# A change to a kernel

A Trainium2 kernel in raw Bass. Each change is traced through the code before it is run; then its result is given, and at the end why.

## The inputs

From the reference program:

~~~python
D_MODEL = 2048
BATCH = 1
SEQ = 256
DEPTH = 1
NUM_MIXERS = 2
EPS = 1e-6
ATT_HEAD_DIM = 64
ATT_Q_HEADS = D_MODEL // ATT_HEAD_DIM
ATT_KV_HEADS = ATT_Q_HEADS // 8
ATT_GROUP = ATT_Q_HEADS // ATT_KV_HEADS
WINDOW = 128
ATT_BLOCK = WINDOW
ROPE_THETA = 10000.0
QKV_WIDTH = (ATT_Q_HEADS + 2 * ATT_KV_HEADS) * ATT_HEAD_DIM
SSM_D_INNER = 2 * D_MODEL
SSM_HEAD_DIM = 64
SSM_HEADS = SSM_D_INNER // SSM_HEAD_DIM
SSM_GROUPS = 8
SSM_HEADS_PER_GROUP = SSM_HEADS // SSM_GROUPS
SSM_STATE = 128
SSM_CONV = 4
SSM_CHUNK = 256
SSM_CONV_DIM = SSM_D_INNER + 2 * SSM_GROUPS * SSM_STATE
SSM_IN_WIDTH = SSM_D_INNER + SSM_CONV_DIM + SSM_HEADS
SSM_NORM_GROUP = SSM_D_INNER // SSM_GROUPS
D_FF = -(-(8 * D_MODEL) // (3 * 256)) * 256
N_ATTN_LAYERS = (DEPTH + NUM_MIXERS - 1) // NUM_MIXERS
N_SSM_LAYERS = DEPTH // NUM_MIXERS
DEPTH_2 = 2
CHUNK = 64
N_A_LAYERS = DEPTH_2 // 2
N_B_LAYERS = DEPTH_2 - N_A_LAYERS
A_INNER = 2 * D_MODEL
A_HEADS = 8
A_DV = A_INNER // A_HEADS
def setup_inputs(seed=0):
    out = dict(first_inputs(seed))
    for name, value in second_inputs(seed + 1).items():
        if name != "x":
            out[name + "_2"] = value
    return out
def setup_inputs(seed=0):
    import zlib
    import numpy as np
    out = dict(_drawn_inputs(seed))
    spreads = {}
    factors = {'mixer_norm': 8.0,
     'ffn_norm': 5.032,
     'attn_q_norm': 8.0,
     'attn_k_norm': 8.0,
     'attn_sinks': 21.608,
     'g_post_2': 23.848,
     'a_conv_b_2': 64.0,
     'a_g_head_2': 31.608,
     'kv_ada_b_2': 17.595,
     'kv_g_2': 37.927,
     'ada_b_2': 6.431,
     'g_pre_2': 5.75,
     'a_conv_w_2': 3.17,
     'b_rel_2': 4.819}
    for name, (base, spread) in spreads.items():
        noise = np.random.default_rng([zlib.crc32(name.encode()), seed]).standard_normal(out[name].shape)
        drawn = base * np.exp(spread * noise) if base else spread * noise
        out[name] = jnp.asarray(drawn.astype(out[name].dtype))
    for name, factor in factors.items():
        out[name] = (out[name] * factor).astype(out[name].dtype)
    return out
~~~

## The kernel

This version passes the check below. Parts that the changes do not touch are left out, as marked.

~~~python
from contextlib import ExitStack
import numpy as np
import concourse.bass as bass
from concourse import mybir
F32 = mybir.dt.float32
F32R = mybir.dt.float32r
BF16 = mybir.dt.bfloat16
I32 = mybir.dt.int32
ALU = mybir.AluOpType
ACT = mybir.ActivationFunctionType
AX = mybir.AxisListType
D = 2048
# ... lines 13 to 25 left out
NROW = 208
# ... lines 27 to 29 left out
YT_ATT, YT_FFN, YT_MIX, YT_KV, YT_BAND = 0, (12, 20, 28), (34, 42), 50, 58
PAIRS = [(0, 0, 4), (1, 0, 2), (1, 2, 2)]
# ... lines 32 to 39 left out
    def wait_ge(self, sem, value):
        if value > self.met.get(id(sem), 0):
            self.met[id(sem)] = value
            self.engine.wait_ge(sem, value)
# ... lines 44 to 55 left out
def ticks(n):
    for _ in range(n):
        yield
# ... lines 59 to 120 left out
class Plan:
    def __init__(self, stream):
        self.stream = stream
        self.slot = {}
# ... lines 125 to 129 left out
        for i, (kind, what, _) in enumerate(stream):
            n[kind] += 1
            self.count[i] = n[kind]
            if kind == "G" or (kind == "A" and what[2] == 7):
# ... lines 134 to 136 left out
                self.slot[i] = slots
                slots += 1
        self.slots = slots
        self.lower = []
        self.batch = []
        p = gs = 0
        for g in range(slots):
            lo = p
            while p < len(stream) and (gs <= g + (LOOK if g >= 8 else 0) or p not in self.slot):
                gs += p in self.slot
# ... lines 147 to 149 left out
        for g in range(slots):
            lo = p
            while p < len(stream) and (gs <= g + (LOOK if g >= 64 else LOOK - 1 if g >= 8 else 0) or p not in self.slot):
                gs += p in self.slot
                p += 1
            self.lower.append(range(lo, p))
def score(plan):
    at = {"g": 0, "chunk": 0, "rows": 0}
    def half(g, name, k, j, par, first, last, need, ts, end):
        return ("half", g, j, name, 2 * k + j, par, first and j == 0, last and j == 1, need, ts, end if j else None)
    def unit(name, k, par, first, last, need):
# ... lines 161 to 164 left out
        yield ("slot", g)
        for j in range(2):
            yield half(g, name, k, j, par, first, last, need(2 * k + j, 1), (0, 1), "unit")
            if j == 1:
                at["g"] += 1
            yield ("tick",)
# ... lines 171 to 177 stand in the diff
                if j == 0:
                    yield from mid.get(n, ())
            yield ("tick",)
            yield from after.get(n, ())
        at["g"] += 4 * t
# ... lines 183 to 186 left out
    def banks(ver):
        return lambda kt, t: ver + (POS[4 * t + kt // 4] if kt < 8 else kt // 2 + 1)
    def done(kt, t):
        return 0
    def chunk(name, need=done, nk=8, after={}, k0=0):
        par = at["chunk"] % 2
        at["chunk"] += 1
        for k in range(k0, nk):
            yield from unit(name, k, par, k == 0, k == nk - 1, need)
            yield from after.get(k, ())
    def outproj(name, need, nk, out, cut=(), tail=2, after=({}, {}), split=None):
        pars = [at["chunk"] % 2, (at["chunk"] + 1) % 2]
        at["chunk"] += 2
        n0 = nk - tail
        edges = (0,) + cut + (n0,)
        for a, b in zip(edges, edges[1:]):
            for c in (0, 1):
                for k in range(a, b):
                    yield from unit(name, k, pars[c], k == 0, False, need)
        for c in (0, 1):
            for k in range(n0, nk):
                yield from unit(name, k, pars[c], False, k == nk - 1, need)
            yield ("out", out, c, pars[c], at["g"], (0, 1))
        for c in (2, 3):
            par = at["chunk"] % 2
            if c == 3 and split:
                at["chunk"] += 1
# ... lines 214 to 219 stand in the diff
                                 lambda: ("out", out, c, par, at["g"], (1,)))
            else:
                yield from chunk(name, need, nk, after[c - 2])
                yield ("out", out, c, par, at["g"], (0, 1))
    def norm_2(second_rows, second_out):
        g = at["g"]
        yield ("mean_x", 2, 0)
        yield ("upper", g + 1)
        yield ("upper", g + 2)
        yield ("scaled", 2, 0)
        yield ("scaled", 2, 1)
        yield from second_rows(mid={2: [("turned", 2, 0)]}, after={2: [("turned", 2, 1)]})
        yield ("shifted", 2, 0)
        yield ("upper_T", 2, 0)
        yield ("lower", g + 1)
        yield ("lower_T", 2, 0)
        yield ("shifted", 2, 1)
        yield ("upper_T", 2, 1)
        yield ("upper", g + 3)
        yield ("lower", g + 2)
        yield second_out()
# ... lines 241 to 252 stand in the diff
        yield ("mean_x", 3, 0)
# ... lines 254 to 298 stand in the diff
        yield ("gated", 1, 0, par)
        for c in range(4):
            yield ("post", 1, 0, c)
        yield from second_rows()
        yield second_out()
        yield ("mean_y", 1, 1)
        yield ("gated", 1, 1, par)
        for c in range(4):
            yield ("post", 1, 1, c)
    def last():
        return (at["chunk"] - 1) % 2, at["g"]
    yield ("turn", 0, 0, 0)
    after = {k: [("turn", 0, k + 1, 0)] for k in range(7)}
    after[2].append(("start", "rotary"))
    after[7] = [("square_in", 0)]
    yield from chunk("X", pairs(0), after=after)
    yield ("start", "kv") + last()
    for g in range(4):
        yield from chunk("X", after={1: [("square_in", 1)], 3: [("square_in", 2)], 4: [("square_in", 3)],
# ... lines 318 to 322 left out
    yield from outproj("Y", steps(YT_ATT), 8, "wo", cut=(4, 6), tail=1,
                       after=({1: turn[0:1], 3: turn[1:2], 5: turn[2:3], 7: turn[3:4]},
                              {2: turn[4:5], 5: turn[5:6]}))
    after = {1: [("stats", 1)] + turn[6:7], 2: turn[7:8]}
    need = pairs(8)
    for gi, (f0, n) in enumerate(FFN_GROUPS):
# ... lines 329 to 331 left out
        for f in range(n):
            yield from chunk("X", need, after=after)
            need, after = done, {}
            ends = [last()]
            yield ("start", "ffn", f0 + f, f, YT_FFN[gi], ends, free)
            yield from chunk("X")
            ends.append(last())
        yield from outproj("Y", pairs(YT_FFN[gi]), 2 * n, "down%d" % gi, split=norm_2 if gi == 2 else None)
    free = at["g"]
    for h in range(8):
# ... lines 342 to 348 stand in the diff
            if c == 0:
                yield ("start", "mix", h, ends, free)
        if h % 4 == 3:
            yield from outproj("Y", pairs(YT_MIX[h // 4]), 8, "aout%d" % (h // 4), split=norm_3 if h == 7 else None)
            free = at["g"]
# ... lines 354 to 360 stand in the diff
        yield from chunk("Y")
        yield ("start", "values", j) + last()
    free = at["g"]
    yield ("band_begin", at["g"])
    for j in range(4):
        yield from chunk("X", pairs(24) if j == 0 else done)
        for _ in range(4 if j else 0):
            yield ("tick",)
        yield ("start", "band", j, free) + last()
        yield from chunk("X")
        yield ("start", "gate_z", j) + last()
    yield from outproj("Y", pairs(YT_BAND), 8, "bout", split=last_rows)
def attention_steps(qready, at):
    begun = []
    k = 0
    while len(begun) < 12 or k <= begun[-1] + STEP_END:
        P = len(begun)
        if P < 12 and (not begun or k >= begun[-1] + (5 if P < 10 else 4)) and (P // 3, PAIRS[P % 3][0]) in qready:
            begun.append(k)
        for P, k0 in enumerate(begun):
            if k - k0 in at:
                at[k - k0](P)
# ... lines 383 to 395 left out
    pv(3)
STAT = {k: i + 1 for i, k in enumerate([0, 1, (2, 0), (2, 1), ("y0", 0), (3, 0), ("y0", 1), (3, 1), ("y1", 0), ("y1", 1)])}
SQUARES = {(2, 0): 19, (2, 1): 20, ("y0", 0): 27, (3, 0): 30, ("y0", 1): 31, (3, 1): 35, ("y1", 0): 42, ("y1", 1): 43}
ORDER = (0, 1, 4, 5, 2, 6, 3, 7)
# ... lines 400 to 406 stand in the diff
N_CONST = 10
TWO_PI = 2.0 * np.pi
MAGIC = 1.5 * 2.0 ** 23
def turn_parts():
    parts, rest = [], TWO_PI
    for bits in (5, 13, 21):
        q = float(np.floor(rest * 2.0 ** bits) / 2.0 ** bits)
        parts.append(q)
        rest -= q
    return parts + [float(np.float32(rest))]
TURN = turn_parts()
def build(nc, A, out):
    ctx = ExitStack()
    with ctx:
# ... lines 421 to 427 left out
        XTH = sb("XTH", [128, 16, 256], F32R)
        XTL = sb("XTL", [128, 16, 256], F32R)
        YTH = sb("YTH", [128, 16, 256], F32R)
        YTL = sb("YTL", [128, 16, 256], F32R)
        X = sb("X", [128, 2, 2048])
        YA = sb("YA", [128, 2, 2048])
        GG = sb("GG", [128, 2048])
# ... lines 435 to 449 left out
        PS = [ctx.enter_context(nc.psum_tensor(f"PS{i}", [128, 512], F32)) for i in range(8)]
        Gb = [[PS[0], PS[1]], [PS[2], PS[3]]]
# ... lines 452 to 457 left out
        s_cols, s_rows, s_pos, s_wg, s_z, s_out = (sem(f"s_{n}") for n in ("cols", "rows", "pos", "wg", "z", "out"))
# ... lines 459 to 461 left out
        s_const, s_rm, s_rst, s_v = (sem(f"s_{n}") for n in ("const", "rm", "rst", "v"))
        s_xh, s_xt, s_yh, s_yt = (sem(f"s_{n}") for n in ("xh", "xt", "yh", "yt"))
        s_ats, s_atv, s_raw, s_a2, s_rows_t = (sem(f"s_{n}") for n in ("ats", "atv", "raw", "a2", "rows_t"))
# ... lines 465 to 469 left out
        s_add, s_sq, s_sg, s_mid, s_ya, s_post = (sem(f"s_{n}") for n in ("add", "sq", "sg", "mid", "ya", "post"))
# ... lines 471 to 490 left out
        rows = ar(8368, NROW)
        posi = AR[:, 4418:4420].bitcast(I32)
        SCR = [acc.rearrange("p a k -> p (a k)"), ZG.rearrange("p a k -> p (a k)")]
        XN = ar(0, 4, 2, 512)
# ... lines 495 to 504 left out
        QS = ar(3072, 2, 512)
# ... lines 506 to 515 left out
        def weights_of(P):
            _, (t, _, n) = P // 3, PAIRS[P % 3]
# ... lines 518 to 544 left out
        Ut = YA[:, 0, 0:128]
        GS = YA[0:16, 0, 128:384]
        KT = YA[:, :, :].rearrange("p a (h k) -> p (a h) k", k=256)
# ... lines 548 to 558 left out
        def pieces(n, i, b, xs_):
            s, m = (POS[i] - 1) % 4, 512 // KTS[i]
            sc, sh = (COLS[VSC0], COLS[VSH0]) if n == 2 else (COLS[VSCK], COLS[VSHK])
            k0 = 4 * (i % 4) if i < 8 else 2 * (i - 8)
            return [(b[:, m * (x - xs_[0]):m * (x - xs_[0]) + m], AT[:, s, m * x:m * x + m],
                     mods[:, sc, k0 + x:k0 + x + 1], mods[:, sh, k0 + x:k0 + x + 1]) for x in xs_]
# ... lines 565 to 571 left out
        def tensor_program(e):
            w = Waits(e)
            tasks = Tasks()
            gfree = [[None, None], [None, None]]
            filled = [0] * 4
            freed = [None] * 4
            busy = [False] * 4
            since = [0] * 4
            turn_no = [0]
            def take(key, counted=True):
                i = min((k for k in range(4) if not busy[k]), key=lambda k: since[k])
                busy[i] = True
                if freed[i]:
                    w.wait_ge(*freed[i])
                filled[i] += counted
                TB[key] = (i, filled[i])
                return Tb[i], s_tf[i]
            def give(key, sem, value):
                i = TB[key][0]
                busy[i] = False
                turn_no[0] += 1
                since[i] = turn_no[0]
                freed[i] = (sem, value)
# ... lines 595 to 599 left out
            def turn_x(n, k):
                if n == 0:
                    return
                b, full = take(("norm", n, k))
                w.wait_ge(s_const, N_CONST)
                w.wait_ge(s_add, 2 * (k // 2) + 2)
                four_turns(b, lambda j, t: X[:, t, 256 * k + 128 * j:256 * k + 128 * j + 128], full)
                give(("norm", n, k), s_xt, 8 * n + k + 1)
            def turned(n, i):
                t, c = (i // 4, i % 4) if i < 8 else (1, (i - 8) // 2)
                w.wait_ge(s_xn, 8 * (n - 2) + NTH[4 * t + c])
                for key, xs_ in banks_of(n, i):
                    b, full = take(key)
                    for m, x in enumerate(xs_):
                        if i < 8:
                            o = e.transpose(b[:, 128 * m:128 * m + 128], XN[:, c, t, 128 * x:128 * x + 128], ident[:])
                            continue
                        f = 256 * (i % 2) + 128 * x
                        for r in range(2):
                            o = e.transpose(b[:, 256 * m + 128 * r:256 * m + 128 * r + 128], XN[:, c, r, f:f + 128],
                                            ident[:])
                    o.then_inc(full, 1)
                for key, _ in banks_of(n, i):
                    if n == 2:
                        give(key, s_xh, 16 + POS[i])
                    else:
                        give(key, s_raw, POS[i])
            def kv(par, g):
                gfree[par] = [(s_v1, 1), (s_v1, 2)]
                yield from ticks(16)
                for t in range(2):
                    b, full = take(("kd", t))
# ... lines 632 to 638 left out
            def attn_q(g, par, _):
                gfree[par] = [(s_qr, 2 * g + 1), (s_qr, 2 * g + 2)]
                yield from ticks(4)
                for t in range(2):
                    b, full = take(("q", g, t))
# ... lines 644 to 651 left out
            def attn_all():
                def score_(P):
                    g, (t, j0, n) = P // 3, PAIRS[P % 3]
                    k = 128 * (1 + t)
                    banks = [take(("s", P, a)) for a in range(2)]
# ... lines 657 to 666 left out
                def turn(P):
                    t, _, n = PAIRS[P % 3]
# ... lines 669 to 678 left out
                def pv(P):
                    g, (t, j0, n) = P // 3, PAIRS[P % 3]
                    b, _ = take(("o", P), False)
# ... lines 682 to 691 left out
            def ffn(f, slot, ver, ends, free):
# ... lines 693 to 699 left out
                for half in range(2):
                    b, full = take(("mid", f, half))
                    w.wait_ge(s_mid, 2 * f + 2)
                    four_turns(b, lambda j, t: MID[:, t, 128 * (2 * half + j):128 * (2 * half + j) + 128], full)
                    give(("mid", f, half), s_yt, ver + 2 * slot + half + 1)
                    yield
            def gates(_):
                b, full = take("gate")
# ... lines 708 to 722 left out
                b, full = take("gate_t")
# ... lines 724 to 730 left out
                b, full = take("gate_sum")
# ... lines 732 to 738 left out
                yield
                b, full = take("gate_c")
                w.wait_ge(s_gate, 6)
                for t in range(2):
# ... lines 743 to 749 stand in the diff
                    i = e.transpose(b[:, 8 * t:8 * t + 8], MM[:, 128 * t:128 * t + 128], ident[0:8, 0:8])
                i.then_inc(full, 1)
                give("gate_m", s_gate, 9)
                yield
            def mix(h, ends, free):
# ... lines 755 to 758 left out
                for half in range(2):
                    b, full = take(("qkT", h, half))
# ... lines 761 to 766 left out
                b, full = take(("decay", h))
# ... lines 768 to 775 left out
                b, full = take(("qk", h))
# ... lines 777 to 785 left out
                b, full = take(("den", h))
# ... lines 787 to 794 left out
                b, full = take(("num", h, 0))
                e.matmul(b[:, :], PM[:, 0:128], VV[:, 0], start=True, stop=True).then_inc(full, 1)
                yield
                b, full = take(("num", h, 1))
# ... lines 799 to 808 left out
                for half in range(2):
                    b, full = take(("mixT", h, half))
# ... lines 811 to 814 left out
            def to_T(key, n):
                yield from ticks(4)
                for half in range(2):
# ... lines 818 to 821 left out
                    give((key, n, half), s_kq, 2 * n + half + 1)
                    yield
            def keys(j, par, _):
                gfree[par] = [(s_qc0, j + 1), (s_qc1, j + 1)]
                yield from to_T("kT", j)
            def values(j, par, _):
# ... lines 828 to 832 left out
            def gate_z(j, par, _):
# ... lines 834 to 836 left out
            def band(j, free, par, _):
                gfree[par] = [(s_qc0, 4 + j + 1), (s_qc1, 4 + j + 1)]
                yield from to_T("qT", 4 + j)
                def score_(hh):
                    h, n = 4 * j + hh, 4 * j + hh
                    b, full = take(("bs", n))
# ... lines 843 to 846 left out
                def turn(hh):
                    n = 4 * j + hh
                    b, full = take(("bp", n))
# ... lines 850 to 854 left out
                def pv(hh):
                    n = 4 * j + hh
                    b, full = take(("bo", n))
# ... lines 858 to 868 left out
                for half in range(2):
                    b, full = take(("bT", j, half))
# ... lines 871 to 875 left out
            def out(what, c, par, _, ts):
                for t in ts:
                    if what in ("aout0", "aout1", "bout"):
                        n = ("aout0", "aout1", "bout").index(what)
                        gfree[par][t] = (s_ya, 8 * n + 2 * c + t + 1)
                    else:
                        added[0] += 1
                        gfree[par][t] = (s_add, added[0])
            n_warm = [0]
            def warm(n):
                n_warm[0] += 1
                b, _ = take(("warm", n_warm[0]), False)
                w.wait_ge(s_const, 2)
                for _ in range(n):
                    e.matmul(b[:, :].rearrange("p (a k) -> p a k", k=128), ones[:],
                             ones[:].unsqueeze(1).to_broadcast([128, 4, 128]), start=True, stop=True)
                give(("warm", n_warm[0]), s_const, 2)
            def fold(g):
                v, c = plan.folds[g]
                b, _ = take(("fold", v, c), False)
                w.wait_ge(s_hi, g + 1)
                w.wait_ge(s_lo, g + 1)
                w.wait_ge(s_const, N_CONST)
# ... lines 899 to 904 left out
            kinds = {"kv": kv, "attn_q": attn_q, "attn_all": attn_all, "ffn": ffn, "gates": gates, "mix": mix,
                     "keys": keys, "values": values, "band": band, "gate_z": gate_z}
            warm(18)
            for what, *a in score(plan):
# ... lines 909 to 913 left out
                elif what in ("slot", "ready"):
# ... lines 915 to 917 left out
                elif what == "half":
                    g, j, name, kt, par, first, last, need, ts, end = a
                    TH, TL = (XTH, XTL) if name == "X" else (YTH, YTL)
# ... lines 921 to 924 left out
                    if need:
                        w.wait_ge(s_xt if name == "X" else s_yt, need)
                    for t in ts:
                        p, x, y = Gb[par][t][:, :], TH[:, kt, 128 * t:128 * t + 128], TL[:, kt, 128 * t:128 * t + 128]
# ... lines 929 to 935 left out
                elif what == "turned":
                    turned(*a)
                elif what == "warm":
                    warm(*a)
# ... lines 940 to 943 left out
        def scalar_program(e):
            w = Waits(e)
            tasks = Tasks()
            def full(key):
                i, n = TB[key]
                w.wait_ge(s_tf[i], n)
                return Tb[i]
            def filled(key):
# ... lines 952 to 979 left out
            def shifted(n, i):
                if not BY_ACT[n, i]:
                    return
                key, xs_ = banks_of(n, i)[0]
                b = full(key)
                w.wait_ge(s_sum, 2 if n == 2 else 4)
                if POS[i] > 4:
                    w.wait_ge(*((s_xt, 16 + POS[i] - 4) if n == 2 else (s_yt, YT_KV + POS[i] - 4)))
# ... lines 988 to 990 left out
            def raw(i):
                w.wait_ge(s_sum, 6)
                if i < 8:
                    t, c = i // 4, i % 4
                    dst = RAW[c][:, :, 128 * t:128 * t + 128]
                else:
                    dst = RAW[(i - 8) // 2][:, 2 * (i % 2):2 * (i % 2) + 2]
                m = 512 // KTS[i]
                for key, xs_ in banks_of(3, i):
                    b = full(key)
                    o = e.activation(dst[:, xs_[0]:xs_[-1] + 1],
                                     b[:, 0:m * len(xs_)].rearrange("p (a k) -> p a k", k=m), ACT.Copy)
                o.then_inc(s_raw, 1)
            def upper_T(n, i):
# ... lines 1005 to 1008 left out
                Y, done = (XTH, s_xh) if n == 2 else (YTH, s_yh)
                e.activation(operand(Y, i), shifted_of(i), ACT.Copy).then_inc(done, 1)
# ... lines 1011 to 1031 left out
            def kv(par, g):
                w.wait_ge(s_unit, g)
                for t in range(2):
                    e.activation(SQ2[:, 256 * t:256 * t + 256], Gb[par][t][:, 0:256], ACT.Square).then_inc(s_hsq, 1)
# ... lines 1036 to 1043 left out
            def attn_q(g, par, unit):
# ... lines 1045 to 1047 left out
                head_squares(Gb[par][1][:, :], 2 + 2 * g + 1)
# ... lines 1049 to 1084 left out
            def ffn(f, slot, ver, ends, free):
# ... lines 1086 to 1089 left out
                for t in range(2):
                    e.activation(SGT[:, t], Gb[ends[0][0]][t][:, :], ACT.Silu, scale=rst[:, t:t + 1]).then_inc(s_sg, 1)
                yield from ticks(21)
                for half in range(2):
                    s = 4 * slot + 2 * half
                    w.wait_ge(s_unit, free)
                    halves_T(("mid", f, half), (s, s + 1), None, None)
# ... lines 1097 to 1101 left out
            def gates(_):
                yield from ticks(11)
                b = full("gate")
                e.activation(GS, b[0:16, 0:256], ACT.Copy).then_inc(s_gact, 1)
                yield from ticks(2)
                w.wait_ge(s_gate, 3)
# ... lines 1108 to 1114 stand in the diff
            def mix(h, ends, free):
                at = lambda k, hh=h: NMV * hh + MV[k]
                w.wait_ge(s_unit, ends[0][1])
                if h:
                    w.wait_ge(*filled(("qkT", h - 1, 1)))
                e.activation(QK[:, 0], Gb[ends[0][0]][0][:, :], ACT.Copy).then_inc(s_mixa, 1)
# ... lines 1121 to 1135 left out
                e.activation(VV[:, 0], Gb[ends[1][0]][0][:, :], ACT.Copy).then_inc(s_mixa, 1)
# ... lines 1137 to 1148 left out
                for t in range(2):
                    e.activation(G1[:, t], Gb[ends[2][0]][t][:, :], ACT.Sigmoid).then_inc(s_mixa, 1)
                yield from ticks(16)
                w.wait_ge(s_unit, ends[3][1])
                e.activation(SG[:, 0:512], Gb[ends[3][0]][0][:, :], ACT.Sigmoid)
                e.activation(SG[:, 512:1024], Gb[ends[3][0]][1][:, :], ACT.Sigmoid).then_inc(s_mixa, 1)
# ... lines 1155 to 1161 left out
            def to_T(key, n, dst):
# ... lines 1163 to 1165 left out
                for half in range(2):
                    b = full((key, n, half))
# ... lines 1168 to 1174 left out
            def qc(n, par, g):
# ... lines 1176 to 1178 left out
                e.activation(QC[:, 0], Gb[par][0][:, :], ACT.Copy).then_inc(s_qc0, 1)
# ... lines 1180 to 1182 left out
            def values(j, par, g):
                w.wait_ge(s_unit, g)
                e.activation(V2[:, 0, 512 * j:512 * j + 512], Gb[par][0][:, :], ACT.Copy).then_inc(s_v20, 1)
                yield
            zdone = {}
            def gate_z(j, par, g):
# ... lines 1189 to 1192 left out
                for t in range(2):
                    e.activation(ZG[:, t], Gb[par][t][:, :], ACT.Silu).then_inc(s_z2, 1)
# ... lines 1195 to 1224 left out
            def out(what, c, par, g, ts):
                for t in ts:
# ... lines 1227 to 1229 left out
                    elif what in ("aout1", "bout"):
                        n = ("aout0", "aout1", "bout").index(what)
                        w.wait_ge(s_ya, 8 * n + 2 * c + t + 1)
# ... lines 1233 to 1238 left out
            def batch(g):
                for i in plan.batch[g]:
                    kind, what, _ = stream[i]
# ... lines 1242 to 1258 left out
            w.wait_ge(s_const, 5)
# ... lines 1260 to 1288 left out
        def vector_program(e):
# ... lines 1290 to 1298 left out
            def step(i):
                n_v[0] += 1
                i.then_inc(s_v, 1)
            def settle():
                w.wait_ge(s_v, n_v[0])
# ... lines 1304 to 1341 left out
            def scaled(n, i):
# ... lines 1343 to 1347 left out
            def shifted(n, i):
                if (n, i) not in AT_DVE:
                    return
                key, xs_ = banks_of(n, i)[-1]
                b = full(key)
                w.wait_ge(s_sum, 2 if n == 2 else 4)
                if POS[i] > 4:
                    w.wait_ge(*((s_xt, 16 + POS[i] - 4) if n == 2 else (s_yt, YT_KV + POS[i] - 4)))
# ... lines 1356 to 1358 left out
            def lower_T(n, i):
# ... lines 1360 to 1445 left out
            def kv(par, g):
# ... lines 1447 to 1462 left out
                for t in range(2):
                    turned = QS[:, t, 0:256]
# ... lines 1465 to 1475 left out
            def attn_q(g, par, unit):
                w.wait_ge(s_unit, unit)
                def turned(t):
# ... lines 1479 to 1485 left out
                    rope(Gb[par][t][:, :], 8, CGq, SGq, t, QS[:, t], number + 1).then_inc(s_q, 1)
# ... lines 1487 to 1499 left out
            def attn_all():
                def score_(P):
# ... lines 1502 to 1504 left out
                    w.wait_ge(s_const, N_CONST)
# ... lines 1506 to 1519 left out
                def scale(P):
# ... lines 1521 to 1523 left out
                    step(e.reciprocal(pair(u, 11, j0, n), pair(u, 7, j0, n)))
                    settle()
# ... lines 1526 to 1528 left out
                def pv(P):
                    g, (t, j0, n) = P // 3, PAIRS[P % 3]
                    b = Tb[TB["o", P][0]]
                    h, l = (Y[:, 4 * g + j0:4 * g + j0 + n, 128 * t:128 * t + 128] for Y in (YTH, YTL))
# ... lines 1533 to 1537 left out
            def ffn(f, slot, ver, ends, free):
                yield from ticks(16)
                par, g = ends[1]
                for t in range(2):
                    w.wait_ge(s_sg, 2 * f + t + 1)
                    w.wait_ge(s_unit, g)
                    if f:
                        w.wait_ge(*filled(("mid", f - 1, 1)))
                    e.scalar_tensor_tensor(out=MID[:, t], in0=Gb[par][t][:, :], scalar=rst[:, t:t + 1],
                                           in1=SGT[:, t], op0=ALU.mult, op1=ALU.mult).then_inc(s_mid, 1)
                yield from ticks(5)
                for half in range(2):
                    s = 4 * slot + 2 * half
                    lows_Y(("mid", f, half), (s, s + 1), None)
# ... lines 1552 to 1556 left out
            def gates(_):
# ... lines 1558 to 1560 left out
                e.tensor_tensor(gat, b[:, 0:32].rearrange("p (t c) -> p t c", t=2),
                                rows[:, RG:RG + 16].unsqueeze(1).to_broadcast([128, 2, 16]),
# ... lines 1563 to 1571 left out
                e.tensor_copy(gB, b[:, 0:16].rearrange("p (t c) -> p t c", t=2)).then_inc(s_gate, 1)
                w.wait_ge(s_gate, 5)
                e.tensor_tensor(gc, gat[:, :, 0:8], gB, ALU.subtract).then_inc(s_gate, 1)
                yield from ticks(2)
                b = full("gate_c")
# ... lines 1577 to 1583 stand in the diff
            def mix(h, ends, free):
                at = lambda k, hh=h: NMV * hh + MV[k]
                ata = lambda k: NMA * h + MA[k]
                par, g = ends[0]
                w.wait_ge(s_unit, g)
                if h:
                    w.wait_ge(*filled(("qkT", h - 1, 1)))
                e.tensor_copy(QK[:, 1], Gb[par][1][:, :]).then_inc(s_mix, 1)
                def conv(half, j):
# ... lines 1593 to 1596 left out
                    step(e.tensor_scalar(o, u, wt[3], cols[:, CCB + wcol:CCB + wcol + 1], ALU.mult, ALU.add))
                    for s in (1, 2, 3):
                        settle()
                        i = e.scalar_tensor_tensor(out=o[:, s:256], in0=u[:, 0:256 - s], scalar=wt[3 - s],
                                                   in1=o[:, s:256], op0=ALU.mult, op1=ALU.add)
                        if s < 3 or j == 0:
                            step(i)
# ... lines 1604 to 1629 left out
                e.tensor_copy(VV[:, 1], Gb[par][1][:, :]).then_inc(s_mix, 1)
# ... lines 1631 to 1634 left out
                step(e.tensor_tensor(d1, b[:, 0:2], thr[:, :, h], ALU.max))
                settle()
# ... lines 1637 to 1639 left out
                step(e.reciprocal(rr1, d1))
                yield from ticks(3)
                settle()
                w.wait_ge(s_mixa, ata("sn1"))
                step(e.tensor_tensor(q1, rr1, rr1, ALU.mult))
# ... lines 1645 to 1659 left out
                for t in range(2):
                    s = SG[:, 512 * t:512 * t + 512]
                    e.tensor_tensor(s, s, Gb[par][t][:, :], ALU.mult).then_inc(s_mix, 1)
# ... lines 1663 to 1674 left out
            def qc(n, par, g):
# ... lines 1676 to 1678 left out
                e.tensor_copy(QC[:, 1], Gb[par][1][:, :]).then_inc(s_qc1, 1)
# ... lines 1680 to 1682 left out
            def values(j, par, g):
                yield
                w.wait_ge(s_unit, g)
                e.tensor_copy(V2[:, 1, 512 * j:512 * j + 512], Gb[par][1][:, :]).then_inc(s_v21, 1)
# ... lines 1687 to 1691 left out
            def band(j, free, par, g):
# ... lines 1693 to 1695 left out
                def score_(hh):
# ... lines 1697 to 1708 left out
                    for c in (64, 320):
                        step(e.memset(s[0:64, c:c + 64], NEG))
                    settle()
                    for t in range(2):
                        i = e.tensor_reduce(sm2[:, n, t:t + 1], s[:, 128 * t:128 * t + 128 * (1 + t)], AX.X, ALU.max,
# ... lines 1714 to 1716 left out
                    step(e.reciprocal(sm2[:, n, 4:6], sm2[:, n, 2:4]))
# ... lines 1718 to 1736 left out
            def out(what, c, par, g, ts):
                w.wait_ge(s_rows_t if ts == (0,) else s_unit, g)
                for t in ts:
                    y, x = (Q[:, t, 512 * c:512 * c + 512] for Q in (YA, X))
                    p = Gb[par][t][:, :]
                    if what == "aout1":
                        e.tensor_tensor(y, y, p, ALU.add).then_inc(s_ya, 1)
                    elif what == "bout" and c == 3:
                        continue
                    elif what in ("aout0", "bout"):
                        e.tensor_copy(y, p).then_inc(s_ya, 1)
# ... lines 1748 to 1750 left out
                    return
                n_sq, n_row = (20, 0) if what == "aout1" else (35, 4)
                for t in range(2):
                    y = YA[:, t, 512 * c:512 * c + 512]
# ... lines 1755 to 1768 stand in the diff
                    w.wait_ge(s_post, 4)
                    step(e.tensor_tensor_reduce(XN[:, 3, 1], x, x, 1.0, 0.0, ALU.mult, ALU.add, ssx[:, 3:4]))
            def vector(v, m, h, n, s):
                dst = mods[:, COLS[v], m:m + 1]
# ... lines 1773 to 1796 left out
            freed = {}
            def batch(g):
                for i in plan.lower[g]:
                    kind, what, _ = stream[i]
                    s, n = i % NW, plan.count[i]
                    if kind == "G":
                        low(plan.slot[i], W[:, s])
# ... lines 1804 to 1807 left out
                    elif kind == "A":
# ... lines 1809 to 1812 left out
                        if k == 0:
                            if b in freed:
                                w.wait_ge(*freed[b])
                            step(e.tensor_scalar(a, W[:, s, 0], SC[:, 0:1], None, ALU.mult))
                        else:
                            w.wait_ge(s_ada, n - 1)
                            step(e.scalar_tensor_tensor(out=a, in0=W[:, s, 0], scalar=SC[:, 2 * k:2 * k + 1], in1=a,
                                                        op0=ALU.mult, op1=ALU.add))
                        settle()
                        e.scalar_tensor_tensor(out=a, in0=W[:, s, 1], scalar=SC[:, 2 * k + 1:2 * k + 2], in1=a,
                                               op0=ALU.mult, op1=ALU.add).then_inc(s_ada, 1)
                        if k == 7:
                            w.wait_ge(s_ada, n)
                            low(plan.slot[i], a)
                            freed[b] = (s_lo, plan.slot[i] + 1)
# ... lines 1828 to 1877 left out
        def gpsimd_program(e):
            w = Waits(e)
            for t, v in ((ident[:], 0.0), (onesf, 1.0), (mrow[:], 0.0), (mcT[:], 0.0),
                         (nhalf[:], -0.5)):
                e.memset(t, v).then_inc(s_const, 1)
            w.wait_ge(s_const, 5)
# ... lines 1884 to 1886 left out
            select(ident[:], ALU.not_equal, 1.0, [[-1, 128]], 1).then_inc(s_const, 1)
            select(mrow[:, 0:128], ALU.is_gt, NEG, [[1, 128]], -1).then_inc(s_const, 1)
            select(mrow[:, 128:256], ALU.is_ge, NEG, [[-1, 128]], 1).then_inc(s_const, 1)
            select(mcT[:], ALU.is_ge, NEG, [[1, 128]], -1).then_inc(s_const, 1)
            w.wait_ge(s_const, 9)
            e.tensor_copy(idb[:], ident[:]).then_inc(s_const, 1)
            w.wait_ge(s_const, N_CONST)
# ... lines 1894 to 1941 left out
        def sync_program(e):
            w = Waits(e)
            xd = A["x"][0].rearrange("(t p) d -> p t d", p=128)
            for i, (kind, what, src) in enumerate(stream):
                if i == 0:
                    e.dma_start(cols[:, 0:32], A["cols"][:, 0:32]).then_inc(s_gain, 16)
                if 10 <= i < 18:
                    q = i - 10
                    cs = slice(256 * q, 256 * q + 256)
                    e.dma_start(X[:, :, cs], xd[:, :, cs]).then_inc(s_rx[q], 16)
                if i >= NW:
                    k = i - NW
                    if stream[k][0] == "G":
                        w.wait_ge(s_lo, plan.slot[k] + 1)
# ... lines 1956 to 1964 left out
                if i == 4:
                    e.dma_start(rows, A["rows"].to_broadcast([128, NROW])).then_inc(s_rows, 16)
# ... lines 1967 to 1969 left out
            for t in range(2):
                for c in range(4):
                    w.wait_ge(s_post, 8 + 4 * t + c + 1)
                    cs = slice(512 * c, 512 * c + 512)
                    e.dma_start(od[:, t, cs], X[:, t, cs]).then_inc(s_out, 16)
# ... lines 1975 to 1977 left out
        def _(e):
            tensor_program(e)
        @block.sync
        def _(e):
            sync_program(e)
        @block.scalar
        def _(e):
            scalar_program(e)
        @block.vector
        def _(e):
            vector_program(e)
        @block.gpsimd
        def _(e):
# ... lines 1991 to 1997 left out
def kernel(**inputs):
    import concourse.bacc as bacc
    from concourse.bass_utils import run_bass_kernel_spmd as run
    I = {k: np.asarray(v) for k, v in inputs.items()}
# ... lines 2002 to 2011 left out
    rows = np.concatenate([I["attn_q_norm"][0], I["attn_k_norm"][0], invf, I["attn_sinks"][0], I["a_gate_b_2"][0]])
# ... lines 2013 to 2041 left out
~~~

## The check

Each version is built for the chip and then run in the instruction-level simulator with its race detector on. The run must end, and the outputs must be finite and agree with the reference within bounds. A version can fail by a data race, a semaphore race, a deadlock, NaN or inf, wrong values, a read of memory that it has not written, or a refusal by the build. The simulator fills memory that was never written with NaN and refuses most reads of bytes that still belong to an earlier tile.

## Change 1, to the kernel above

~~~diff
--- before.py
+++ after.py
@@ -171,7 +171,7 @@
     def rows(name, ks, par, nk, need, t, after={}, mid={}):
         for n, k in enumerate(ks):
             g = at["g"] + n
-            yield ("slot" if t == 0 and n == 0 else "ready", g)
+            yield ("ready", g)
             end = "unit" if t else "rows" if k == nk - 1 else None
             for j in range(2):
                 yield half(g, name, k, j, par, k == 0, k == nk - 1, need(2 * k + j, t), (t,), end)
@@ -214,6 +214,8 @@
                 for k in range(nk - 4):
                     yield from unit(name, k, par, k == 0, False, need)
                 at["rows"] += 1
+                yield ("upper", at["g"])
+                yield ("lower", at["g"])
                 yield from rows(name, range(nk - 4, nk), par, nk, need, 0)
                 yield ("out", out, c, par, at["rows"], (0,))
                 yield from split(lambda **at_: rows(name, range(nk - 4, nk), par, nk, need, 1, **at_),
@@ -241,12 +243,12 @@
         yield ("lower_T", 2, 1)
         yield ("lower", g + 3)
         yield ("mean_x", 2, 1)
-        yield from first_rows("X", 2, banks(16))
+        yield from first_rows()
     def norm_3(second_rows, second_out):
         g = at["g"]
+        yield ("gated", 0, 0, None)
         yield ("mean_y", 0, 0)
         yield ("upper", g + 1)
-        yield ("gated", 0, 0, None)
         for c in range(4):
             yield ("post", 0, 0, c)
         yield from second_rows()
@@ -254,45 +256,81 @@
         yield ("upper", g + 2)
         yield second_out()
         yield ("scaled", 3, 0)
-        yield ("warm", 12)
+        yield ("warm", 10)
         yield ("turned", 3, 0)
+        yield ("warm", 4)
         yield ("lower", g + 1)
-        yield ("mean_y", 0, 1)
-        yield ("gated", 0, 1, None)
         yield ("shifted", 3, 0)
         yield ("upper_T", 3, 0)
+        yield ("upper", g + 3)
+        yield ("mean_y", 0, 1)
         yield ("scaled", 3, 1)
         yield ("turned", 3, 1)
+        yield ("warm", 2)
         yield ("lower_T", 3, 0)
-        yield ("upper", g + 3)
-        yield ("lower", g + 2)
-        yield ("post", 0, 1, 0)
         yield ("shifted", 3, 1)
         yield ("upper_T", 3, 1)
-        yield ("post", 0, 1, 1)
+        yield ("lower", g + 2)
+        yield ("gated", 0, 1, None)
+        for c in range(4):
+            yield ("post", 0, 1, c)
         yield ("lower_T", 3, 1)
         yield ("lower", g + 3)
-        yield ("post", 0, 1, 2)
-        yield ("post", 0, 1, 3)
         yield ("mean_x", 3, 1)
-        yield from first_rows("Y", 3, banks(YT_KV))
-    def first_rows(name, n, need):
+        need = banks(YT_KV)
         g = at["g"]
         par = at["chunk"] % 2
-        raw = lambda *o: [("raw", i) for i in o] if n == 3 else []
+        yield ("upper", g)
+        yield from raw(0)
+        yield ("scaled", 3, 4)
+        yield ("lower", g)
+        yield ("scaled", 3, 5)
+        yield from rows("Y", range(4), par, 8, need, 0, after={1: [("warm", 8)], 2: [("turned", 3, 4)],
+                                                             3: [("turned", 3, 5)]})
+        yield from shift(3, 4)
+        yield from raw(1)
+        yield ("scaled", 3, 2)
+        yield ("scaled", 3, 6)
+        yield from shift(3, 5)
+        yield from raw(4)
+        yield from rows("Y", range(4), par, 8, need, 1, after={0: [("turned", 3, 12)], 3: [("turned", 3, 13)]})
+        yield from shift(3, 12)
+        yield ("upper", g + 1)
+        yield ("lower", g + 1)
+        yield ("upper", g + 2)
+        yield ("scaled", 3, 3)
+        yield ("scaled", 3, 7)
+        yield ("lower", g + 2)
+        yield from shift(3, 13)
+        yield from raw(5)
+        yield ("upper", g + 3)
+        yield ("lower", g + 3)
+    def raw(i):
+        yield ("raw", i)
+    def shift(n, i):
+        yield ("shifted", n, i)
+        yield ("upper_T", n, i)
+        yield ("lower_T", n, i)
+    def first_rows():
+        n, need = 2, banks(16)
+        g = at["g"]
+        par = at["chunk"] % 2
         fill = [[("upper", g + x), ("lower", g + x)] for x in range(4)]
-        begin = [("start", "gates", g)] if n == 2 else []
-        yield from rows(name, range(4), par, 8, need, 0, mid={3: [("turned", n, 4)]}, after={
+        yield from fill[0]
+        yield from rows("X", range(4), par, 8, need, 0, mid={3: [("turned", n, 4)]}, after={
             0: [("scaled", n, 4), ("scaled", n, 5)],
-            3: [("turned", n, 5), ("shifted", n, 4), ("upper_T", n, 4), ("scaled", n, 2), ("lower_T", n, 4)]
-            + raw(0, 1) + [("shifted", n, 5), ("upper_T", n, 5), ("scaled", n, 6), ("lower_T", n, 5)] + begin})
-        yield from rows(name, range(4), par, 8, need, 1, after={
-            0: fill[1] + raw(4, 5) + [("scaled", n, 3), ("scaled", n, 7), ("turned", n, 12)],
-            1: fill[2] + later(n, 12), 2: fill[3] + [("turned", n, 13)], 3: later(n, 13) + [("turned", n, 14)]})
-    def later(n, i):
-        return [("shifted", n, i), ("upper_T", n, i), ("lower_T", n, i)] + ([("raw", i)] if n == 3 else [])
-    def rest(name, n, need):
-        return chunk(name, need, k0=4, after={4: later(n, 14) + [("turned", n, 15)], 5: later(n, 15)})
+            3: [("turned", n, 5), ("shifted", n, 4), ("upper_T", n, 4), ("scaled", n, 2), ("lower_T", n, 4),
+                ("shifted", n, 5), ("upper_T", n, 5), ("scaled", n, 6), ("lower_T", n, 5), ("start", "gates", g)]})
+        yield from rows("X", range(4), par, 8, need, 1, after={
+            0: fill[1] + [("scaled", n, 3), ("scaled", n, 7), ("turned", n, 12)],
+            1: fill[2] + list(shift(n, 12)), 2: fill[3] + [("turned", n, 13)],
+            3: list(shift(n, 13)) + [("turned", n, 14)]})
+    def rest(n):
+        if n == 2:
+            return chunk("X", banks(16), k0=4, after={4: list(shift(2, 14)) + [("turned", 2, 15)], 5: shift(2, 15)})
+        return chunk("Y", banks(YT_KV), k0=4, after={
+            4: [("turned", 3, 14), ("raw", 12)] + list(shift(3, 14)), 5: [("turned", 3, 15), ("raw", 13)]
+            + list(shift(3, 15)), 6: [("raw", 14), ("raw", 15)]})
     def last_rows(second_rows, second_out):
         par = last()[0]
         yield ("mean_y", 1, 0)
@@ -342,7 +380,7 @@
         ends = []
         for c in range(4):
             if h == 0 and c == 0:
-                yield from rest("X", 2, banks(16))
+                yield from rest(2)
             else:
                 yield from chunk("X")
             ends.append(last())
@@ -354,7 +392,7 @@
     yield ("start", "second")
     for j in range(4):
         if j == 0:
-            yield from rest("Y", 3, banks(YT_KV))
+            yield from rest(3)
         else:
             yield from chunk("Y")
         yield ("start", "keys", j) + last()
@@ -400,7 +438,7 @@
 NTH = {i: n + 1 for n, i in enumerate(ORDER)}
 POS = {i: n + 1 for n, i in enumerate((0, 1, 4, 5, 12, 13, 14, 15))}
 BY_ACT = {(2, 0): 2, (2, 1): 4, (2, 4): 2, (2, 5): 4, (2, 12): 2, (2, 13): 2, (2, 14): 2, (2, 15): 2,
-          (3, 0): 4, (3, 1): 4, (3, 4): 2, (3, 5): 4, (3, 12): 2, (3, 13): 0, (3, 14): 2, (3, 15): 0}
+          (3, 0): 2, (3, 1): 4, (3, 4): 2, (3, 5): 4, (3, 12): 2, (3, 13): 2, (3, 14): 2, (3, 15): 2}
 KTS = {i: 4 if i < 8 else 2 for i in POS}
 AT_ACT = {x: n + 1 for n, x in enumerate(x for x in BY_ACT if BY_ACT[x])}
 AT_DVE = {x: n + 1 for n, x in enumerate(x for x in BY_ACT if BY_ACT[x] < KTS[x[1]])}
@@ -743,7 +781,7 @@
                     i = e.transpose(b[0:8, 128 * t:128 * t + 128], gc[:, t], ident[:])
                 i.then_inc(full, 1)
                 give("gate_c", s_gate, 7)
-                yield from ticks(2)
+                yield from ticks(4)
                 b, full = take("gate_m")
                 w.wait_ge(s_gate, 8)
                 for t in range(2):
@@ -1108,7 +1146,7 @@
                 e.activation(gt2, gt, ACT.Exp).then_inc(s_gact, 1)
                 w.wait_ge(s_gact, 3)
                 e.activation(gt, gt2, ACT.Ln, bias=onesf[:, 0:1]).then_inc(s_gact, 1)
-                yield from ticks(7)
+                yield from ticks(9)
                 w.wait_ge(s_gate, 9)
                 e.activation(thr, gt2, ACT.Exp, scale=-1.0).then_inc(s_gact, 1)
                 yield
@@ -1577,7 +1615,7 @@
                 e.tensor_copy(SG[0:8, 0:256], b[0:8, 0:256]).then_inc(s_gate, 1)
                 w.wait_ge(s_gate, 7)
                 e.tensor_tensor_scan(MM, SG[0:8, 0:256], SG[0:8, 0:256], 0.0, ALU.max, ALU.max).then_inc(s_gate, 1)
-                yield from ticks(2)
+                yield from ticks(4)
                 b = full("gate_m")
                 e.tensor_tensor(gt2, gB, b[:, 0:16].rearrange("p (t c) -> p t c", t=2), ALU.add).then_inc(s_gate, 1)
                 yield
@@ -1755,14 +1793,15 @@
                     w.wait_ge(s_sq, n_sq + 2 * c + t + 1)
                     w.wait_ge(s_row, n_row + c + 1)
                     step(e.tensor_tensor(y, y, GG[:, 512 * c:512 * c + 512], ALU.mult))
+            ZL = [XN[:, 3, 0], XN[:, 2, 1]]
             def gated(p, t, par):
-                y = YA[:, t, 1536:2048]
                 w.wait_ge(s_row, 4 * p + 4)
-                step(e.tensor_tensor(y, Gb[par][t][:, :] if p else y, GG[:, 1536:2048], ALU.mult))
+                settle()
+                step(e.tensor_tensor(ZL[t], Gb[par][t][:, :] if p else YA[:, t, 1536:2048], GG[:, 1536:2048], ALU.mult))
             def post(p, t, c):
                 w.wait_ge(s_rst, STAT["y%d" % p, t])
                 settle()
-                y, x = YA[:, t, 512 * c:512 * c + 512], X[:, t, 512 * c:512 * c + 512]
+                y, x = ZL[t] if c == 3 else YA[:, t, 512 * c:512 * c + 512], X[:, t, 512 * c:512 * c + 512]
                 e.scalar_tensor_tensor(out=x, in0=y, scalar=rst[:, t:t + 1], in1=x, op0=ALU.mult,
                                        op1=ALU.add).then_inc(s_post, 1)
                 if (p, t, c) == (0, 0, 3):
~~~

### Trace

1. Hunks in order.
- `rows`: the first yield becomes `("ready", g)` always.
- `outproj`: adds `("upper", at["g"])` and `("lower", at["g"])` before the t = 0 rows of a split chunk.
- `norm_2`: calls `first_rows()`.
- `norm_3`: `("gated", 0, 0, None)` moves ahead of `("mean_y", 0, 0)`. The warms are split 10/4/2, and `gated(0,1)` and its first post move later. The kv start is inlined, with `raw` and `shift` reordered.
- `first_rows`, `rest`: specialised per n; `later` becomes `shift`.
- `BY_ACT`: (3,0) goes 4 to 2, (3,13) 0 to 2, (3,15) 0 to 2. This changes the split between ScalarE and VectorE and the Tb banks taken.
- `gates` on three engines: ticks 2 to 4, 7 to 9, 2 to 4.
- `gated`/`post`: the column-3 product goes to `ZL` = `XN[:, 3, 0]` and `XN[:, 2, 1]` instead of in place in YA, and `gated` gains a `settle()`.

2. Slots. Does the loss of `("slot", g)` in `rows` lose a conversion? The diff supplies explicit upper/lower pairs in its place. In `outproj` the pair precedes `rows`; in `first_rows`, `yield from fill[0]` precedes it; in `norm_3`, `("upper", g)` and `("lower", g)` precede the first trip. Slots g+1 to g+3 of a split chunk are served in `norm_3`: upper g+1, g+2, g+3, then lower g+1, g+2, g+3. For the kv start, g+1 to g+3 come after the t = 1 rows in the list, but the t = 0 rows for k = 1 already need slot g+1 on the tensor engine. Can ScalarE and VectorE reach g+1 while TensorE waits? Besides `upper` and `lower` g, their items before it are raw 0, scaled 4 and 5, shift 4, raw 1, scaled 2 and 6, shift 5, raw 4, shift 12. Shift 4 needs `turned(3,4)`, which TensorE issues only after k = 2 of the t = 0 rows, hence after slots g+1 and g+2.

3. Following step 2: in the generator text, `yield from rows("Y", range(4), par, 8, need, 0, after={1: ..., 2: [("turned", 3, 4)], ...})` precedes `shift(3, 4)` and `("upper", g + 1)`. If `ready` makes TensorE wait on `s_hi >= g+2` and ScalarE only does `upper(g+1)` after `shifted(3,4)`, that would be a cycle. Does `ready` act on ScalarE and VectorE too? In the old `first_rows`, `rows(..., 0)` ran k = 0..3 with `fill[1]` only in the t = 1 call, and `shifted 4` came in `after[3]`, following `turned 4` in `mid[3]`. There too slots g+1 to g+3 were filled after the t = 0 rows. The t = 0 halves have `ts = (0,)` over k = 0..3, each on slot g+n, so the old order had the same shape. That order passed, so the conversion behind `ready` must let t = 0 through: the handling at 909 to 917 and the halves' wait at 921 to 924 are left out, as are the ScalarE and VectorE dispatchers, and the printed lines do not show which engine converts on `ready`. The new order differs only in putting `turned(3,4)` after k = 2 instead of mid k = 3, an earlier point for TensorE. No printed line makes the cycle new; it stays open.

4. Tb banks around the warms. Does `take` stall for ever? `take` picks the least recently given bank of four, and `turned` gives at once with `(s_raw, POS[i])`. Starting at bank 0: warm(10) takes 0; `turned(3,0)`, now two keys if `BY_ACT` 2 of 4 splits it, takes 1 and 2; warm(4) takes 3; `turned(3,1)` takes 0; warm(2) takes 1, which waits `s_raw >= 1`. That increment comes from `raw(0)`, listed after `mean_x(3,1)`. `raw(0)` needs `full` of banks 1 and 2, already issued, and `s_sum >= 6`. The posts for t = 1 need `second_out`, whose matmuls precede the warms on TensorE. No printed dependence of `raw(0)` leads back to TensorE work after warm(2), though the producers of `s_sum` are left out. No cycle is visible.

5. `BY_ACT` counts. `AT_ACT` and `AT_DVE` are derived from the table. (3,13) and (3,15) now appear in both, with 2 of 4 and 2 of 2. `KTS[13]` is 2, so BY_ACT 2 means all by ScalarE and none by VectorE; `AT_DVE` requires `BY_ACT < KTS`, so they leave VectorE. `shifted` on each engine tests those tables. (3,0) at 2 of 4 uses `banks_of(...)[0]` and `[-1]`, as (3,4) does already. Consistent.

6. Gate ticks. The deltas are +2 on TensorE, +2 on ScalarE and +2 on VectorE, and the semaphore values 7, 8, 9 stay. They only delay `gate_m`; closed.

7. `ZL` overlap. `XN[:, 3, 0]` spans columns 3072 to 3583 of the region at 0, and `XN[:, 2, 1]` spans 2560 to 3071. In `norm_3`, `turned(3,0)` and `(3,1)` read c = 0 and 1 only. `scaled(3,6)` and `scaled(3,3)` come after `post(0,1,3)` in the list, on the same VectorE stream. The `post` scratch is `XN[:, 3, 1]`, disjoint from both. For p = 1, whether band buffers share those columns is set in left-out lines.

8. `gated(0, 0, None)`. It reads `YA[:, 0, 1536:2048]`. Who writes those bytes last? VectorE in `out("aout1", 3, par, ..., (0,))`: `e.tensor_tensor(y, y, p, ALU.add).then_inc(s_ya, 1)`. The increment is on `s_ya`, value 8·1 + 2·3 + 0 + 1 = 15. It is not a `step`, so `n_v` does not count it.

9. What lies between that write and the read on VectorE? For c < 3 the tail waits `s_sq, n_sq + 2 * c + t + 1` before multiplying. For c = 3 the column is left to `gated`; the three lines ahead of `return` are left out, but the printed tail would handle both t, which cannot apply to a one-t call. Then `split` begins, and the first item is now `gated(0,0)`. Its waits are `w.wait_ge(s_row, 4)`, about GG's four pieces, and `settle()`, which is `w.wait_ge(s_v, n_v[0])`. The newest counted step includes the c = 2 multiply, issued before the c = 3 add. Neither wait covers the add.

10. What ordered it before? `("mean_y", 0, 0)` came first. `SQUARES["y0", 0]` is 27 = 20 + 2·3 + 0 + 1, the square of exactly this piece. ScalarE takes it only after `w.wait_ge(s_ya, 8 * n + 2 * c + t + 1)`, here 15. A wait for that statistic chains the add to the read through ScalarE. With `gated` moved in front, the chain comes after the read.

11. Does the VectorE queue order the read behind the write? The Trainium skill's VectorE page says the DRAIN between two VectorE operations does not make a same-engine read after write safe, and that a semaphore removes the stale read. The kernel keeps to that with `step`/`settle` pairs. No intervening printed VectorE instruction with a fresh wait exists: `upper` is ScalarE's, and `lower(g+1)` comes later.

12. `gated(0, 1, None)` follows `mean_y(0,1)` in the new order, so it keeps the chain. `gated(1, t, par)` reads PSUM after `mean_y`, and that order is unchanged. Only the first call is exposed.

13. Weighing. The first fault met on the printed lines is the unordered read after write on `YA[:, 0, 1536:2048]`: VectorE add with `s_ya` 15, then `gated(0,0)` waiting only `s_row` 4 and `s_v`. It holds on every schedule unless a left-out line of `out` waits for `s_ya`. The possible cycles of steps 3 and 4 rank below it, being unshown. The forecast is a data race reported at `gated(0, 0, None)`.

Verdict before the run: it fails with a data race (chance of passing: 27 in 100).

### Result

The version failed with a data race.

~~~text
RaceCondition: Single-core race (core 0)
READ(YA) without proper synchronization with prior op WRITE(YA) which is DVE instruction #1922, but this READ is only synchronized with DVE instructions through #1921.
Prior Instruction I-22538 : DVE TensorTensor wait:S[s_rows_t]>=2 out=[dt.float32@YA_set+1536:[[4096, 128], [1, 512]]] in=[dt.float32@YA_set+1536:[[4096, 128], [1, 512]], dt.float32@PS0_set:[[512, 128], [1, 512]]] op=AluOpType.add  update:S[s_ya]++1
Current Instruction I-22541 : DVE TensorTensor wait:S[s_v]>=264 out=[dt.float32@AR_set+3072:[[8576, 128], [1, 512]]] in=[dt.float32@YA_set+1536:[[4096, 128], [1, 512]], dt.float32@GG_set+1536:[[2048, 128], [1, 512]]] op=AluOpType.mult  update:S[s_v]++1
~~~

## Trying a fix

Steps 8 to 11 found this. DVE #1922, the `aout1` add with `s_ya` as its update, wrote `YA+1536`; the read into `AR+3072` is `gated(0, 0, None)`, whose `s_v` >= 264 does not cover that add: the read is synchronized only through #1921. Waiting for `s_ya` 15 + t keeps the early call.

~~~diff
--- before.py
+++ after.py
@@ -1797,4 +1797,6 @@
             def gated(p, t, par):
                 w.wait_ge(s_row, 4 * p + 4)
+                if p == 0:
+                    w.wait_ge(s_ya, 15 + t)
                 settle()
                 step(e.tensor_tensor(ZL[t], Gb[par][t][:, :] if p else YA[:, t, 1536:2048], GG[:, 1536:2048], ALU.mult))
~~~

The adds of column 3 in `aout1` raise `s_ya` to 15 and 16, and VectorE issues each before the matching `gated`, so the wait closes the read and should add no cycle. The product goes to `ZL`, so the square may still read YA beside it. The risk is a second fault hidden so far: the reuse of the AR columns under `ZL`, which rests on left-out lines, or the slot order of step 3. That keeps the chance moderate. Chance of passing: 69 in 100.

The patched version deadlocked.

~~~text
DeadlockException: Deadlock detected!
simulate(): machine quiescent with 25 timeline(s) still parked — deadlock:
  core 0 I-10350: parked on DeviceAcquire { device: Engine { engine: PE, component: WAIT_STAGE }, role: OTHER, parts: DeviceParts { mask: 65535, mode: 0 } }
  core 0 I-10350: parked on SemWait { wait: SyncWait { sync_type: semaphore, id: 152, ant_name: Some("s_raw"), wait_mode: sem_ge_imm, wait_value: Some(2), wait_reg: None }, receive_overhead_ns: 29 }
  core 0 I-10351: parked on DeviceAcquire { device: Engine { engine: PE, component: WAIT_STAGE }, role: OTHER, parts: DeviceParts { mask: 65535, mode: 0 } }
  core 0 I-10353: parked on DeviceAcquire { device: Engine { engine: PE, component: WAIT_STAGE }, role: OTHER, parts: DeviceParts { mask: 65535, mode: 0 } }
[cut]
~~~

### A second try, on top of the first

The race is gone and a deadlock that it hid shows. A PE instruction, I-10350, waits for `s_raw` >= 2. Only `turned(3, 1)` gives a bank with that value, `POS[1]`, and `raw(1)` supplies it. Call the banks a to d, assuming no fold between: warm(10) a, `turned(3, 0)` b and c, warm(4) d, `turned(3, 1)` a, warm(2) b, warm(8) c, then `turned(3, 4)` d and a. Its second key thus needs `raw(1)`, which the change lists after `shift(3, 4)`. VectorE's share of that shift needs the second key, and ScalarE's `upper_T(3, 4)` likely waits for that share, so `raw(1)` is never reached. Step 4 stopped at warm(2). `raw(1)` must come before `shift(3, 4)`; this keeps every warm. Later banks wait for `raw(4)` and `raw(5)`, already listed early enough.

~~~diff
--- before.py
+++ after.py
@@ -288,6 +288,6 @@
         yield from rows("Y", range(4), par, 8, need, 0, after={1: [("warm", 8)], 2: [("turned", 3, 4)],
                                                              3: [("turned", 3, 5)]})
+        yield from raw(1)
         yield from shift(3, 4)
-        yield from raw(1)
         yield ("scaled", 3, 2)
         yield ("scaled", 3, 6)
~~~

`raw(1)` needs only the bank of `turned(3, 1)`, filled before, and `s_sum` >= 6, which `raw(0)` has met, so the cycle opens. By the same count `turned(3, 12)` takes a warm's bank, `turned(3, 13)` needs `s_raw` 3 and `turned(3, 15)` needs 4, all reachable. Writing `RAW[1]` earlier may meet an old reader, and the columns under `ZL` in the second half are still untested, which keeps some doubt. Chance of passing: 72 in 100.

The patched version passed the check.

The pass confirms both cures: the first run lost the race, and the swap of two lines opened the cycle. The fold-free bank count and the "likely" wait of `upper_T(3, 4)` were guesses at left-out lines; neither was shown alone. All warms stay. ScalarE now does `raw(1)` before its share of `shift(3, 4)`. For t = 1 the `s_ya` wait may be spare, as `mean_y(0, 1)` comes first. The patched version was not run on a chip.

## Why change 1 failed

A wait orders the work behind the increments that it counts, and behind whatever those instructions had themselves waited for. Here the `s_v` steps counted by `settle()` were all issued before the add, and the wait for `s_row` 4 did not order the add either. By the Trainium skill's VectorE page the pipeline drain does not make a same-engine read after write safe. The page measured stale values where the tail of a just-written tile is read at once; the shape here, a whole piece read from its start, was not run on a chip. In the earlier order `("mean_y", 0, 0)` stood first and likely protected the read through ScalarE's square; its body is not printed.

The second fault has another rule: `take` waits for the release of the bank's last user, so that release must not be queued behind work that needs the bank. The earlier order had no `("warm", 8)` in the t = 0 rows and listed `turned(3, 4)` at other places in the bank rotation.

The trace in hindsight. The forecast was right, by the true cause of the first failure. Steps 8 and 9 decided it.

The deadlock lay in what step 4 left open. Its bank count ended at warm(2), before `("warm", 8)` and `turned(3, 4)` in the t = 0 rows, so "No cycle is visible" held only for the part counted. Its start at bank 0 is a choice of name for the first bank and does not matter if no other bank is taken in between.

Step 3 is false in "differs only in putting `turned(3,4)` after k = 2": `upper(g+1)` also moved, from after k = 0 of the t = 1 rows to after all of them, and `raw(0)` moved ahead of the rows. Step 5 is false in "appear in both, with 2 of 4": KTS is 2 there, so both leave `AT_DVE`, as its next sentence finds. Step 2 is false in placing `lower` g+1 after `upper` g+3: in the new `norm_3` it comes before.

Step 3's "must let t = 0 through" was a guess; step 10 rests on `mean_y`, left out. Steps 2 and 3 also overlooked the printed loops of `Plan`, which let the batch of slot g run on to slot g + LOOK (for some `lower` batches LOOK - 1), so `("upper", g + 1)` need not be what first converts slot g+1; the value of LOOK is not printed. The patched version keeps that order of the slots and passes, so step 3's doubt of a deadlock falls.

To carry over. When a call is moved ahead of another in a hand-synchronised VectorE stream, check which semaphore the last writer of its input increments: a `settle()` on `s_v` does not by itself cover a write that increments only `s_ya`. It needs a wait for that increment, for one on a later compute instruction of the same engine, or for one that some instruction raised after having waited for it, or else an explicit drain. When calls that take rotating banks are added or moved, count the banks through to the last call of the changed stretch.
